# A change to a kernel

A Trainium2 kernel in Tile. Each change is traced through the code before it is run; then its result is given, and at the end why.

## The inputs

From the reference program:

~~~python
D_MODEL = 1024
BATCH = 1
SEQ = 256
DEPTH = 2
CTX_LEN = 256
GRID_W = 64
N_HEADS = 8
N_KV_HEADS = 2
KV_GROUP = N_HEADS // N_KV_HEADS
HEAD_DIM = 128
ATTN_WIDTH = N_HEADS * HEAD_DIM
KV_WIDTH = N_KV_HEADS * HEAD_DIM
ROPE_AXIS_DIM = HEAD_DIM // 2
ROPE_THETA = 10000.0
Q_BLOCK = 128
HYENA_WIDTH = D_MODEL // 2
HYENA_PROJ = 3 * HYENA_WIDTH
SHORT_CONV = 3
FILTER_EMB = 33
FILTER_BANDS = (FILTER_EMB - 1) // 2
FILTER_HIDDEN = 64
FILTER_OUT_GAIN = 0.05
DECAY_TARGET = 1e-2
FAST_DECAY_PCT = 0.3
SLOW_DECAY_PCT = 1.5
N_BRANCHES = 2
GATE_WIDTH = N_BRANCHES * D_MODEL
PROJ_WIDTH = ATTN_WIDTH + 2 * KV_WIDTH + HYENA_PROJ + GATE_WIDTH
PROJ_SPLITS = (ATTN_WIDTH, ATTN_WIDTH + KV_WIDTH, ATTN_WIDTH + 2 * KV_WIDTH,
               ATTN_WIDTH + 2 * KV_WIDTH + HYENA_PROJ)
D_FF = (8 * D_MODEL + 3 * 256 - 1) // (3 * 256) * 256
N_MOD = 6
EPS = 1e-6
DEPTH_2 = 1
MEM_LEN = 256
HEAD_DIM_2 = 64
CONV_CH = D_MODEL // 4
ATTN_HEADS = (3 * D_MODEL // 4) // HEAD_DIM_2
def setup_inputs(seed=0):
    out = dict(first_inputs(seed))
    for name, value in second_inputs(seed + 1).items():
        if name != "x":
            out[name + "_2"] = value
    return out
def setup_inputs(seed=0):
    import zlib
    import numpy as np
    out = dict(_drawn_inputs(seed))
    spreads = {}
    factors = {'q_norm': 8.0,
     'k_norm': 8.0,
     'conv_b': 3.909,
     'mix_norm_g_2': 2.735,
     'conv_dw_b_2': 3.619,
     'conv_ln_g_2': 4.065,
     'conv_ln_b_2': 5.256,
     'conv_out_g_2': 4.342,
     'attn_out_g_2': 4.543,
     'xattn_norm_g_2': 8.0,
     'mem_norm_g_2': 8.0,
     'moe_norm_g_2': 2.698,
     'b_group_2': 4.195,
     'b_router_2': 8.0,
     'final_norm_g_2': 2.848}
    for name, (base, spread) in spreads.items():
        noise = np.random.default_rng([zlib.crc32(name.encode()), seed]).standard_normal(out[name].shape)
        drawn = base * np.exp(spread * noise) if base else spread * noise
        out[name] = jnp.asarray(drawn.astype(out[name].dtype))
    for name, factor in factors.items():
        out[name] = (out[name] * factor).astype(out[name].dtype)
    return out
~~~

## The kernel

This version passes the check below. Parts that the changes do not touch are left out, as marked.

~~~python
import collections
import itertools
import numpy as np
import concourse.bass as bass
import concourse.tile as tile
from concourse import mybir
from concourse.bass import ds
F32 = mybir.dt.float32
F32R = mybir.dt.float32r
BF16 = mybir.dt.bfloat16
I32 = mybir.dt.int32
AF = mybir.ActivationFunctionType
OP = mybir.AluOpType
AX = mybir.AxisListType.X
D = 1024
KC = D // 128
# ... lines 17 to 22 left out
NE = 32
# ... lines 24 to 33 left out
def column_parameters(p):
# ... lines 35 to 42 left out
    for l in range(2):
        add(f"b_mod{l}", _cols(p["b_mod"][l]))
# ... lines 45 to 52 left out
    for i, b in enumerate(("filt_b1", "filt_b2", "filt_b3")):
# ... lines 54 to 62 left out
def shape_tables():
# ... lines 64 to 67 left out
    col = (pos % 64).astype(np.float32)
    ang = np.concatenate([row[:, None] * inv, col[:, None] * inv], axis=1).astype(np.float64)
# ... lines 70 to 88 left out
    t["ident"] = np.eye(128, dtype=np.float32)
# ... lines 90 to 105 left out
def host_arrays(p):
    p = {k: np.asarray(v) for k, v in p.items()}
    a = {}
    fm = lambda x: x.reshape(SEQ, D).T.reshape(KC, 128, SEQ)
    a["xT"] = np.ascontiguousarray(np.concatenate([fm(p["x"]), fm(p["ctx"])], axis=2).transpose(1, 0, 2))
    a["cols"], at = column_parameters(p)
    a["w_mod"] = np.stack([np.ascontiguousarray(
        w.reshape(KC, 128, 3, 2, 1024).transpose(2, 0, 3, 1, 4)) for w in p["w_mod"]])
    for n, src in (("w_in", "w_in"), ("w_oa", "w_o_attn"), ("w_oh", "w_o_hyena"), ("w_out", "w_out"),
                   ("w_gu", "w_gate_up"), ("w_dn", "w_down")):
        a[n] = np.stack([_units(w) for w in p[src]])
    a["filt_w1"] = np.concatenate(list(p["filt_w1"]), axis=1)
    a["filt_w23"] = np.zeros((128, 256), np.float32)
    for i, w in enumerate((p["filt_w2"], p["filt_w3"])):
# ... lines 120 to 128 left out
    for n, src in (("w_out2", "w_out_2"), ("w_xq", "w_xq_2"), ("w_xk", "w_xk_2"), ("w_xv", "w_xv_2"),
                   ("w_xo", "w_xo_2")):
        a[n] = _units(p[src][0])
    wr = np.concatenate([p["w_group_2"][0], p["w_router_2"][0]], axis=1)
    a["w_route"] = np.ascontiguousarray(wr.reshape(KC, 128, 36).transpose(1, 0, 2))
# ... lines 134 to 164 left out
class Timer:
# ... lines 166 to 169 left out
    FIX = {"PE": 0.0, "DVE": 0.06, "ACT": 0.1, "POOL": 0.9, "DMA": 0.0}
    PER = {"DVE": 1.04e-3, "ACT": 0.83e-3, "POOL": 2e-3}
    def __init__(self):
        self.free = dict.fromkeys(self.FIX, 0.0)
        self.wrote, self.read = {}, {}
    def issue(self, engine, op, aps, kw):
        outs = [aps[0]] + ([kw["accum_out"]] if kw.get("accum_out") is not None else [])
        ins = aps[1:] + [v for k, v in kw.items() if k != "accum_out" and isinstance(v, bass.AP)]
        size = max(int(np.prod(a.shape[1:])) for a in aps)
        if op == "dma_start":
            engine = "DMA"
            start, cost = max(self.free["DMA"], self.free["PE"]), int(np.prod(aps[0].shape)) * 4 / 360e3
        else:
            start = self.free[engine]
            if engine == "PE":
# ... lines 185 to 187 left out
                if "tile_position" in kw:
# ... lines 189 to 192 left out
        for a in ins:
            t, e = self.wrote.get(a.name, (0.0, engine))
            start = max(start, t + (self.LAG if e != engine else 0.0))
        for a in outs:
            t, e = self.wrote.get(a.name, (0.0, engine))
            if e != engine:
                start = max(start, t + self.LAG)
            t, e = self.read.get(a.name, (0.0, engine))
# ... lines 201 to 203 left out
        self.free[engine] = end
        late = self.LATE if engine == "DMA" else 0.0
        for a in ins:
            if self.read.get(a.name, (0.0, engine))[0] <= end:
# ... lines 208 to 210 left out
    def there(self, x):
# ... lines 212 to 219 left out
        return self.wrote.get(x.name, (0.0, ""))[0] + self.LAG
class Engine:
    def __init__(self, timer, engine, name):
        self.timer, self.engine, self.name = timer, engine, name
    def __getattr__(self, op):
        fn, timer, name = getattr(self.engine, op), self.timer, self.name
        def call(*args, **kw):
            aps = [a for a in args if isinstance(a, bass.AP)]
            if aps:
                timer.issue(name, op, aps, kw)
# ... lines 230 to 232 left out
class Engines:
    def __init__(self, nc, timer):
        self.tensor = Engine(timer, nc.tensor, "PE")
        self.vector = Engine(timer, nc.vector, "DVE")
        self.scalar = Engine(timer, nc.scalar, "ACT")
        self.gpsimd = Engine(timer, nc.gpsimd, "POOL")
        self.sync = Engine(timer, nc.sync, "DMA")
        self.values_load = nc.values_load
class Stream:
# ... lines 242 to 246 left out
    def load(self):
        net, (key, unit) = self.net, self.order[self.loaded]
        src = net.a[key[0]]
        for i in key[1:]:
            src = src[:, i] if isinstance(i, slice) else src[i]
        if len(src.shape) == 3:
            src = src.rearrange("p k c -> p (k c)")
        n = src.shape[1]
        t = net.u([128, n])
        net.nc.sync.dma_start(t, src)
        self.raw[self.loaded] = t
        self.loaded += 1
    def prepare(self):
# ... lines 260 to 262 left out
        hi, lo = (Part(net.u([128, n], F32R).rearrange("p (k c) -> p k c", c=128)) for _ in range(2))
# ... lines 264 to 266 left out
    def run(self):
        if self.order is None:
            return
        t, n = self.net.timer, len(self.order)
        while self.loaded < min(n, self.pos + self.loads):
            self.load()
        now = t.free["PE"]
        while self.split < min(self.loaded, self.pos + self.splits):
            d = self.split - self.pos
            if t.there(self.raw[self.split]) > max(now, t.free["ACT"]) + self.net.SOON or \
                    d and max(t.free["ACT"], t.free["DVE"]) > now + self.net.EASE:
                break
            self.prepare()
    def get(self, *key, unit=True):
        self.seen.append((key, unit))
        if self.order is None:
            self.pos += 1
            yield ()
            return (Part(Null(), 0), Part(Null(), 0)) if unit else Null()
        i = self.pos
        assert self.order[i] == (key, unit), (self.order[i], key)
        while self.loaded <= i:
            self.load()
        if not unit:
            t = self.raw[i]
            yield (t,)
            self.pos += 1
            self.split = self.pos
            return self.raw.pop(i)
        if i not in self.got:
            yield (self.raw[i],)
        while i not in self.got:
            self.prepare()
        self.pos += 1
        return self.got.pop(i)
class Squares:
    def __init__(self, net, T):
        self.net, self.T, self.acc, self.ps = net, T, None, None
        self.adds, self.sums = 6 * T // 512 - 1, 2 * T // 512 + 1
    def add(self, xs, last=False):
        net = self.net
        for x in xs:
            first = not last and self.acc is None
            t = net.wp.tile([128, 512], F32, name="acc", tag="acc", bufs=1) if first else net.tmp()
            net.nc.scalar.activation(t.rearrange("p (c t) -> p c t", t=self.T), x, AF.Square)
            if first:
                self.acc = t
            else:
                net.defer(lambda t=t: self.sum(t) if last else self.plus(t), t, engine="PE" if last else "DVE")
    def plus(self, t):
        self.net.nc.vector.tensor_add(self.acc, self.acc, t)
        self.adds -= 1
        if self.adds == 0:
            self.net.defer(lambda: self.sum(self.acc), self.acc, engine="PE")
    def sum(self, t):
        first = self.ps is None
        if first:
            self.ps = self.net.ps()[:, :self.T // 128]
        self.sums -= 1
        self.net.token_sums(self.ps, [t[:, c:c + self.T] for c in range(0, 512, self.T)], first, self.sums == 0)
    def all(self):
        net = self.net
        while self.sums and not net.dry:
            net.tick()
            if self.sums and (net.first_pending() < net.timer.free["PE"] + net.GAP or not net.fill()):
                net.force()
        net.flush()
        return self.ps
# ... lines 335 to 340 stand in the diff
    AFTER = 3
    BEFORE = 4
    MORE = 1
    HALVES = 2
    WARM = 24
    GAP = 0.6
    AHEAD = (6, 16, 27, 34, 27, 28)
    def __init__(self, tc, a, at, orders, dbg, stop):
        self.tc, self.a, self.at, self.dbg, self.stop = tc, a, at, dbg, stop
        self.dry = orders is None
        self.timer = Timer()
        self.nc = tc if self.dry else Engines(tc.nc, self.timer)
        self.pending = collections.deque()
        self.fillers, self.bg = [], []
        self.ahead, self.piece, self.todo = 0, collections.deque(), self.pieces()
        o = orders or [None] * 4
        self.W = Stream(self, o[0], 3, 2)
        self.W_mod = Stream(self, o[1], 4)
        self.W_dft = Stream(self, o[2], 1)
        self.W_mem = Stream(self, o[3], 0, 0)
        self.streams = [self.W, self.W_mod, self.W_dft, self.W_mem]
    def u(self, shape, dt=F32):
        return self.wp.tile(shape, dt, name="u", tag="u", bufs=NSLOT)
    def tmp(self, shape=(128, 512), dt=F32):
        return self.wp.tile(list(shape), dt, name="t", tag="t", bufs=NTMP)
    def small(self, n, dt=F32):
        return self.wp.tile([128, n], dt, name="s", tag="s", bufs=24)
    def ps(self, shape=(128, 512), dt=F32):
        return self.pp.tile(list(shape), dt, name="ps", tag="ps", bufs=8)
    def col(self, name, j=0, n=1):
        i = self.at[name] + j
        return self.cols[:, i:i + n]
    def ahead_of(self, n):
        self.W.loads, self.W.splits = n + self.MORE, n
    def defer(self, fn, *deps, engine="DVE"):
        self.pending.append((deps, engine, fn))
    def tick(self):
        t = self.timer
        again = True
        while again:
            again = False
            for _ in range(len(self.pending)):
                deps, engine, fn = self.pending.popleft()
                if all(t.there(d) <= max(t.free["PE"], t.free[engine]) + self.NEAR for d in deps):
# ... lines 385 to 390 left out
        while len(self.piece) < self.ahead and t.free["DMA"] < t.free["PE"] + 2:
            self.pump(len(self.piece) + 1)
    def when(self, entry):
        return max((self.timer.there(d) for d in entry[0]), default=0.0)
# ... lines 395 to 406 left out
    def stall(self, deps):
        return max((self.timer.there(d) for d in deps), default=0.0) - self.timer.free["PE"]
# ... lines 409 to 472 left out
    def divide(self, items, parts=(), then=None):
        for hi, _, src, *f in items:
            self.nc.scalar.activation(hi, src, AF.Copy, scale=f[0] if f else 1.0)
        def rest():
            for hi, lo, src, *f in items:
                if f:
                    self.nc.vector.scalar_tensor_tensor(lo, src, f[0], hi.bitcast(F32), op0=OP.mult, op1=OP.subtract)
                else:
                    self.nc.vector.tensor_sub(lo, src, hi.bitcast(F32))
# ... lines 482 to 485 left out
        t = self.timer
        if not self.dry:
            eta = max(t.there(items[-1][0]), t.free["DVE"]) + 1.1e-3 * sum(int(np.prod(i[0].shape[1:])) for i in items)
# ... lines 489 to 496 left out
    def gemm(self, keys, xs, T=512, n=None, cuts=None, together=False, stream=None):
# ... lines 498 to 501 left out
        outs = [[] for _ in cuts[1:]]
# ... lines 503 to 511 left out
        if together:
            ws = []
            for key in keys:
                ws.append((yield from stream.get(*key)))
            self.ahead_of(self.AFTER)
            for j in range(len(cuts) - 1):
                for k in range(cuts[j], cuts[j + 1]):
# ... lines 519 to 524 left out
                    for i, w in enumerate(ws):
                        one(i, j, k, w, k == cuts[j] and i % m == 0)
        else:
            for i, key in enumerate(keys):
                w = yield from stream.get(*key)
# ... lines 530 to 548 left out
    def tmps(self, T):
        return [self.tmp().rearrange("p (c t) -> p c t", t=T) for _ in range(2 * T // 512)]
# ... lines 551 to 555 left out
    def chunks(self, n, T, pieces=1):
        parts, tiles = [], []
        for _ in range(n // 2):
            if T > SEQ:
                t = [self.u([128, 2, T], F32R) for _ in range(2)]
# ... lines 561 to 567 left out
    def divide_pair(self, parts, tiles, src):
        self.divide([(hi, lo, s) for (hi, lo), s in zip(tiles, src)], parts)
    def transpose(self, out, in_):
        self.nc.tensor.transpose(out, in_, self.ident)
    def token_sums(self, ps, accs, first=True, last=True):
        for n, acc in enumerate(accs):
            for i in range(acc.shape[1] // 128):
                self.nc.tensor.matmul(ps[:, i:i + 1], acc[:, i * 128:(i + 1) * 128], self.ones[:, 0:1],
# ... lines 576 to 579 left out
        self.nc.vector.tensor_scalar(v, ps, mul, add, op0=OP.mult, op1=OP.add)
# ... lines 581 to 588 left out
        ps = self.ps()[:, :accs[0].shape[1] // 128]
        self.token_sums(ps, accs)
        return (yield from self.spread_rms(ps, width, eps))
    def spread_rms(self, ps, width, eps=1e-6):
# ... lines 593 to 598 left out
    def modulated(self, xs, rb, gain, shift, out, streams=(0, 1), early=False):
        nc = self.nc
        T = SEQ * len(streams)
        def product(x):
            ts = self.tmps(T)
            for t, a in zip(ts, self.by_tile(x, T)):
# ... lines 605 to 609 left out
        parts, tiles = self.chunks(KC, T)
        out += parts
        for p, x in enumerate(xs):
            ts = done[p] if early else product(x)
            for c in range(2):
                t = ts[c * len(ts) // 2][:, c % (512 // T), :]
                for i, s in enumerate(streams):
                    o = t[:, i * SEQ:(i + 1) * SEQ]
                    j = 2 * p + c
                    if s or len(streams) == 1 and c:
                        nc.scalar.activation(o, o, AF.Identity, bias=shift(j, s), scale=gain(j, s))
# ... lines 621 to 624 left out
    def norm_gain(self, xs, rb, name, out):
# ... lines 626 to 628 left out
        for p, x in enumerate(xs):
            t = self.tmps(SEQ)[0]
            for c in range(2):
                nc.vector.scalar_tensor_tensor(t[:, c], x[:, c], self.col(name, 2 * p + c), rb, op0=OP.mult,
# ... lines 633 to 635 left out
    def modulation(self, l, grp):
        nc = self.nc
        ps = None
        for k in range(KC):
            if (l, grp) == (0, 0):
                self.W_dft.loads = min(k // 2, 1)
                self.W.loads = 0 if k < 4 else 3
                self.W_mod.loads = 8 if k < 4 else 2 * (KC - k)
            for half in range(2):
                w = yield from self.W_mod.get("w_mod", l, grp, k, half, unit=False)
                if ps is None:
                    ps = self.ps()
                for i in (2 * half, 2 * half + 1):
                    c = i % 2 * 512
                    nc.tensor.matmul(ps[32 * i:32 * i + 32, :], self.cs[:, k, :], w[:, c:c + 512],
                                     start=k == 0, stop=k == KC - 1, tile_position=(0, 32 * i))
                del w
                yield
        t = self.tmp()
        nc.scalar.activation(t, ps, AF.Copy)
        yield (t,)
        pt = self.ps()
        for b in range(4):
            self.transpose(pt[:, b * 128:(b + 1) * 128], t[:, b * 128:(b + 1) * 128])
        src = pt.rearrange("p (b i s) -> p i b s", b=4, i=4)[:, :, :, :2]
        m = self.mod[l][:, grp * 16:(grp + 1) * 16, :].rearrange("p (i b) s -> p i b s", b=4)
        bias = self.col(f"b_mod{l}", grp * 16, 16).rearrange("p (i b) -> p i b", b=4)
# ... lines 663 to 668 stand in the diff
            self.nc.vector.scalar_tensor_tensor(g[:, :, s], self.mod[l][:, m * 8:m * 8 + 8, s], 1.0,
                                                self.col(f"norm_{which}{l}", 0, 8), op0=OP.add, op1=OP.mult)
        return g
    def sin_of(self, ps, i):
        nc = self.nc
        a, n, r = (self.tmp([128, 256]) for _ in range(3))
        nc.vector.tensor_scalar(a, ps, self.col(f"fb{i}"), self.col(f"ff{i}"), op0=OP.add, op1=OP.mult)
        self.reduce_angle(r, a, n)
        out = self.tmp([128, 256])
        nc.scalar.activation(out, r, AF.Sin)
        return out
    def reduce_angle(self, r, a, n):
        nc = self.nc
        magic = 12582912.0
        nc.vector.tensor_scalar(n, a, float(np.float32(1 / (2 * np.pi))), magic, op0=OP.mult, op1=OP.add)
        nc.vector.tensor_scalar(n, n, -magic, None, op0=OP.add)
        rest, cur = 2 * np.pi, a
        for bits in (9, 11, 11, 24):
            e = np.floor(np.log2(abs(rest)))
            q = 2.0 ** (e - bits + 1)
            c = np.round(rest / q) * q
            rest -= c
# ... lines 691 to 694 left out
    def dft_tables(self, which, use, shape, **axes):
        raw = yield from self.W_dft.get("dft", which, unit=False)
# ... lines 697 to 701 left out
    def load_filter(self):
        z, w1 = self.tmp()[:33, :256], self.tmp()[:33, :128]
        w23 = self.tmp()[:, :256]
# ... lines 705 to 707 left out
    def spectra(self, z, w1, w23):
# ... lines 709 to 713 left out
        for i, w in enumerate((w1, w23[:, :128], w23[:, 128:])):
# ... lines 715 to 719 left out
        for l in range(2):
# ... lines 721 to 723 left out
            for t in range(2):
# ... lines 725 to 728 left out
                f, b = self.tmp(), self.tmp()
# ... lines 730 to 735 left out
            del pf, pb
            for ri, src in ((0, hp), (1, hm)):
                self.K[l].append(self.u([128, 2, 512]))
                s = [Part(self.u([128, 2, 512], F32R)) for _ in range(2)]
                for t in range(2):
                    self.divide([(s[t][:, 0], s[t][:, 1], src[:, t])], [s[t]])
                for fb in range(2):
# ... lines 743 to 749 left out
                    nc.scalar.activation(self.K[l][ri][:, fb], ps, AF.Copy, scale=1.0 / 256)
            self.have_filter[l] = True
    def rope(self, ts):
# ... lines 753 to 755 left out
        sh = [self.tmp()[:, :n * SEQ].rearrange("p (c t) -> p c t", c=n) for _ in ts]
        cos, sin = (self.rope_t[:, i:i + 1, :].to_broadcast([128, n, SEQ]) for i in range(2))
        for t, r in zip(ts, sh):
# ... lines 759 to 763 left out
        for t, r in zip(ts, sh):
            nc.vector.tensor_add(t, t, r)
    def kv_proj(self, l, streams, kT, V):
# ... lines 767 to 774 left out
        def unit(c):
            w = yield from self.W.get("w_in", l, 8 + c)
            o = None
            for i, xs in enumerate(streams):
                for k0 in range(0, KC, 4):
                    while len(xs) < KC:
# ... lines 781 to 784 left out
                    for k in range(k0, k0 + 4):
                        for p in (*w, xs[k]):
                            self.need(p)
                        self.mm3(o[:, i * T:(i + 1) * T], w[0][:, k, :], w[1][:, k, :], xs[k][:, 0, :T],
                                 xs[k][:, 1, :T], k == 0, k == KC - 1)
            self.background()
            return o
        def turned(c, t):
            pt = self.ps()
            for i in range(4):
                self.transpose(pt[:, i * 128:(i + 1) * 128], t[:, i * 128:(i + 1) * 128])
            cs = slice(c * 128, (c + 1) * 128)
            self.divide([(vs[i][:, 0, cs], vs[i][:, 1, cs], pt[:, i * 128:(i + 1) * 128]) for i in range(4)], vs)
        def scaled(j):
            cs = self.ps()
            self.token_sums(cs, [sq[j]])
            r = self.rsqrt(cs[:, :4], 4, 1.0 / 128, 1e-6)
# ... lines 802 to 808 left out
        for j in range(2):
            o = yield from unit(j)
            sq.append(self.tmp())
            kg.append(self.tmp().rearrange("p (c t) -> p c t", c=1))
            nc.scalar.activation(sq[j], o, AF.Square)
            nc.scalar.activation(kg[j][:, 0], o, AF.Copy, scale=self.col(f"k_norm{l}"))
            self.defer(lambda j=j: scaled(j), sq[j], engine="PE")
        for c in range(2):
            o = yield from unit(2 + c)
            t = self.tmp()
            nc.scalar.activation(t, o, AF.Copy)
# ... lines 820 to 822 left out
    def q_proj(self, l, h, g, T, Q, R):
# ... lines 824 to 827 left out
        for p in range(2):
# ... lines 829 to 831 left out
            for a, b in zip(sq, pq):
                nc.scalar.activation(a, b, AF.Square)
            for a, b in zip(t, pq):
                nc.scalar.activation(a, b, AF.Copy, scale=self.col(f"q_norm{l}"))
            def sums(sq=sq, hd=hd):
                cs = self.ps()
                for c in range(2):
                    self.token_sums(cs[:, c * n:], [sq[c * len(sq) // 2][:, c % (512 // T)]])
                r = self.rsqrt(cs[:, :2 * n], 2 * n, 1.0, 128 * 1e-6)
# ... lines 841 to 847 left out
    def softmax(self, ps, n, scale):
        nc = self.nc
        m, nb, sm, rs = ([self.small(1) for _ in ps] for _ in range(4))
        P = [Part(self.tmp()) for _ in ps]
        for i, p in enumerate(ps):
            nc.vector.tensor_reduce(m[i], p[:, :n], axis=AX, op=OP.max)
        for i, p in enumerate(ps):
            nc.vector.scalar_tensor_tensor(nb[i], m[i], -1.0, scale[i], op0=OP.mult, op1=OP.mult)
        for i, p in enumerate(ps):
            nc.scalar.activation(P[i][:, :n], p[:, :n], AF.Exp, bias=nb[i], scale=scale[i], accum_out=sm[i])
# ... lines 858 to 861 left out
        for i in range(len(ps)):
            if not self.dry:
                P[i].eta = self.timer.there(sm[i]) + 0.8
            self.defer(lambda i=i: rest(i), sm[i])
        return P
    def times(self, out, x, col):
        t = self.timer.free
        if t["ACT"] < t["DVE"]:
            self.nc.scalar.activation(out, x, AF.Copy, scale=col)
        else:
            self.nc.vector.tensor_scalar(out, x, col, None, op0=OP.mult)
    def attention(self, kT, V, Q, R, units):
        nc = self.nc
        def scores(u, hs):
# ... lines 876 to 879 left out
            ps = [self.ps() for _ in hs]
            for hh, p in zip(hs, ps):
# ... lines 882 to 914 left out
        for u in units + [None]:
# ... lines 916 to 918 left out
            if last:
                v, PP = last
                yield PP
                PT = [turn(PP, kt) for kt in range(2)]
            if u:
                P += yield from score_steps(u, (2, 3))
            if last:
# ... lines 926 to 929 left out
                if v[3] > 2:
                    PT = [turn(PP, kt) for kt in range(2, 4)]
# ... lines 932 to 938 left out
    def short_conv(self, l, ps, c0, out, then=None):
# ... lines 940 to 943 left out
        for p, o, c in each:
            nc.scalar.activation(o, p, AF.Identity, bias=self.col(f"conv_b{l}", c), scale=self.col(f"conv_w1{l}", c))
        def rest():
            for p, o, c in each:
                o = o.rearrange("p (s t) -> p s t", t=SEQ)
                i = p.rearrange("p (s t) -> p s t", t=SEQ)
                nc.vector.scalar_tensor_tensor(o[:, :, 1:], i[:, :, :-1], self.col(f"conv_w0{l}", c), o[:, :, 1:],
                                               op0=OP.mult, op1=OP.add)
                nc.vector.scalar_tensor_tensor(o[:, :, :-1], i[:, :, 1:], self.col(f"conv_w2{l}", c), o[:, :, :-1],
# ... lines 953 to 956 left out
    def hy_vx(self, l, h, T, VX):
        pairs = self.pairs(T)
        for p in range(2):
# ... lines 960 to 962 left out
            def then(vx=vx, t=t, part=part):
# ... lines 964 to 966 left out
                for a, b in zip(self.by_tile(vx, T), t):
# ... lines 968 to 980 left out
            del pv
# ... lines 982 to 990 left out
    def hyena(self, l, T, VX, X0, HY):
# ... lines 992 to 996 left out
        for s in range(T // SEQ):
# ... lines 998 to 1008 left out
            for fb in range(2):
# ... lines 1010 to 1022 left out
                a, b, c, d = (self.tmp() for _ in range(4))
# ... lines 1024 to 1029 left out
                for ri, src in ((0, a), (1, c)):
                    self.divide([(Y[fb, ri][:, 0], Y[fb, ri][:, 1], src)], [Y[fb, ri]])
            ts = slice(s * SEQ, (s + 1) * SEQ)
            Gh, Gl = yield from self.dft_tables(1, 2 + 2 * l + s, "p (b t) -> p b t", b=4)
            for p in range(2):
                ps = None
                for c in range(2):
                    cs = slice((2 * p + c) * 128, (2 * p + c + 1) * 128)
# ... lines 1038 to 1041 left out
                    for fb in range(2):
                        for ri in range(2):
                            y, b = Y[fb, ri], ri * 2 + fb
                            self.need(y)
                            self.mm3(ps[:, c * SEQ:(c + 1) * SEQ], y[:, 0, cs], y[:, 1, cs], Gh[:, b], Gl[:, b],
# ... lines 1047 to 1090 left out
    def residual(self, ps, p, T, gate, then=None):
# ... lines 1092 to 1106 left out
    def ffn(self, l, h, T, then):
# ... lines 1108 to 1148 left out
    def layer(self, l, sums, then, start=()):
        nc = self.nc
        T = 512 if l == 0 else 256
        mod = self.mod[l]
# ... lines 1153 to 1176 left out
        for _ in norm:
# ... lines 1178 to 1184 left out
        self.W_mod.loads = 2
# ... lines 1186 to 1237 left out
        for _ in self.modulated([x[:, :, :T] for x in self.xp], rb, lambda j, s: g2[:, j, s:s + 1],
                                lambda j, s: mod[:, 24 + j, s:s + 1], h, (0, 1)[:T // SEQ]):
# ... lines 1240 to 1337 left out
    def turn_pair(self, ps, out, scale=None):
        t = self.tmps(SEQ)[0]
        self.nc.scalar.activation(t, ps, AF.Copy)
        def one():
            pt = self.ps().rearrange("p (k c) -> p k c", k=2)
# ... lines 1343 to 1352 left out
    def memory_norm(self):
# ... lines 1354 to 1359 left out
        acc = self.tmps(SEQ)[0]
# ... lines 1361 to 1385 left out
        nc.vector.tensor_reduce(m, ps, axis=AX, op=OP.max)
# ... lines 1387 to 1403 left out
    def turn_probs(self, P, o=None):
        self.need(P)
        pt = self.ps().rearrange("p (k q) -> p k q", k=2)
# ... lines 1407 to 1451 left out
    def dilated_attention(self, Q, K, V, A, then):
        nc = self.nc
        P, PT, turned = {}, {}, self.pairs(SEQ)
        for hd in range(HEADS2 + 3):
# ... lines 1456 to 1472 left out
            if hd >= 3:
# ... lines 1474 to 1477 left out
                pt = PT.pop(g)
                v = V[g // 4]
                ps = self.ps()[:, :SEQ]
                cs = slice(64 * (g % 4), 64 * (g % 4) + 64)
# ... lines 1482 to 1487 left out
    def conformer(self, C, out):
# ... lines 1489 to 1503 left out
        pt = self.ps().rearrange("p (i c) -> p i c", i=2)
# ... lines 1505 to 1510 left out
        nc.vector.tensor_reduce(mu, pt, axis=AX, op=OP.add)
# ... lines 1512 to 1536 left out
    def memory_attention(self, Q, O):
        P, PT = {}, {}
        for hd in range(MEM_HEADS + 2):
# ... lines 1540 to 1553 left out
            if hd >= 2:
# ... lines 1555 to 1558 left out
                pt = PT.pop(g)
                v = self.V2[g]
                ps = self.ps().rearrange("p (c q) -> p c q", c=2)
                for c in range(2):
                    cs = slice(128 * c, 128 * c + 128)
# ... lines 1564 to 1569 left out
    def second(self):
# ... lines 1571 to 1625 left out
        def queries():
            if not self.dry:
                self.ahead = self.AHEAD[0]
            for p0, n in ((0, 2), (2, 1), (3, 1)):
# ... lines 1630 to 1632 left out
                pq = yield from self.gemm(keys, hx, T, n=KC, together=n > 1)
# ... lines 1634 to 1660 left out
    def pump(self, n):
        if self.dry:
            return
        for name, e, k in itertools.islice(self.todo, max(0, n - len(self.piece))):
            src = self.a[name][e][k]
            if name != "w2":
                src = src.rearrange("p k c -> p (k c)")
            halves = self.spare.pop(0) if self.spare else None
            if halves is None:
                t = self.u([128, 1024])
                self.nc.sync.dma_start(t, src)
                halves = t[:, :512], t[:, 512:]
            else:
                for i, t in enumerate(halves):
                    self.nc.sync.dma_start(t, src[:, 512 * i:512 * i + 512])
            self.piece.append(halves)
    def start_moe(self):
# ... lines 1678 to 1680 left out
        self.wr = self.tmp()[:, :KC * 36].rearrange("p (k n) -> p k n", k=KC)
# ... lines 1682 to 1685 left out
        bef = self.tmp()
        nc.gpsimd.dma_start(bef[:, :128], a["before"])
        self.tri = self.tmp((128, 512), BF16)[:, :256].rearrange("p (a b) -> p a b", a=2)
        nc.vector.tensor_copy(self.tri[:, 0], bef[:, :128])
        nc.vector.memset(self.tri[:, 1], 1.0)
        nc.vector.tensor_mul(self.wr, self.wr, self.col("moe_norm_g", 0, KC)[:, :, None].to_broadcast([128, KC, 36]))
        self.se = Squares(self, SEQ)
        self.stash = [self.dp.tile([128, 2, SEQ], F32, name=f"stash{p}") for p in range(4)]
        self.acc = None
    def leave(self, p):
        nc = self.nc
        x = self.xs[p]
        self.se.add([x], last=p == 3)
        nc.gpsimd.dma_start(self.stash[p], x)
        def rest():
            if p == 0:
                self.acc = [[self.ps() for _ in range(2)] for _ in range(2)]
# ... lines 1703 to 1707 left out
            for i in range(2):
                for c in range(2):
                    c0 = (2 * (p % 2) + c) * 128
                    nc.tensor.matmul(self.acc[i][p // 2][:, c0:c0 + 128], x[:, c, i * 128:(i + 1) * 128], self.ident,
# ... lines 1712 to 1718 left out
    def route(self):
# ... lines 1720 to 1723 left out
        H = [[self.u([128, 2, 512], F32R) for _ in range(2)] for _ in range(2)]
        for b in range(2):
            for i in range(2):
                nc.scalar.activation(H[i][b][:, 0], self.acc[i][b], AF.Copy, scale=r[:, i:i + 1])
        def low(b, c=slice(None)):
            for i in range(2):
                V.scalar_tensor_tensor(H[i][b][:, 1, c], self.acc[i][b][:, c], r[:, i:i + 1],
                                       H[i][b][:, 0, c].bitcast(F32), op0=OP.mult, op1=OP.subtract)
        pp = self.ps()
        for _ in range(self.WARM):
            nc.tensor.matmul(pp[:, :128], self.ident, self.ident, start=True, stop=True)
# ... lines 1735 to 1751 left out
        m1, sel1, w = best(em, NE, self.ties[:, 4:])
# ... lines 1753 to 1755 left out
        M = self.tmp((128, 512), BF16)[:, :64].rearrange("p (i e) -> p i e", i=2)
# ... lines 1757 to 1766 left out
        OH = [self.u([128, NE, CAP], F32R) for _ in range(2)]
# ... lines 1768 to 1780 left out
        TT(t, m2, m1, op=OP.subtract)
# ... lines 1782 to 1801 left out
    def moe(self):
        nc = self.nc
        self.spare = [tuple(self.tab[:, i:i + 2].rearrange("p a b -> p (a b)") for i in (0, 2))]
        self.spare += [(self.tmp(), self.tmp()) for _ in range(self.HALVES)]
# ... lines 1806 to 1810 left out
        acc = self.acc
# ... lines 1812 to 1815 left out
        def gather(b):
            for k in range(0, KC, 2):
                if b < 2:
                    t = self.tmp().rearrange("p (c s) -> p c s", c=2)
# ... lines 1820 to 1834 left out
                nc.vector.tensor_scalar(X[b, k], ps[:, 0], self.col("moe_norm_g", k), None, op0=OP.mult)
                nc.scalar.activation(X[b, k + 1], ps[:, 1], AF.Copy, scale=self.col("moe_norm_g", k + 1))
                yield
        def rest():
# ... lines 1839 to 1847 left out
            B.extend(self.u([128, 4, SEQ], F32R) for _ in range(2))
# ... lines 1849 to 1867 left out
        for g in range(8):
            pg, pu = self.ps(), self.ps()
            for kq in range(4):
# ... lines 1871 to 1873 left out
                for po in (pg, pu):
                    ws = [self.piece.popleft() for _ in range(4)]
                    for kk in range(2):
                        k = 2 * kq + kk
                        for i in range(4):
                            e = 4 * g + i
                            nc.tensor.matmul(po[32 * i:32 * i + 32], X[g // 2, k][:, e % 8 * CAP:(e % 8 + 1) * CAP],
                                             ws[i][kk], start=k == 0, stop=k == KC - 1,
                                             tile_position=(0, 32 * i))
                    del ws
                    self.pump(self.AHEAD[3 if g == 0 else 4 if g == 1 else 5])
            t = self.tmp()
            nc.scalar.activation(t, pg, AF.Silu)
            nc.vector.tensor_mul(t, t, pu)
            del pg, pu, po
            pt = self.ps()
            for f in range(4):
                self.transpose(pt[:, f * 128:(f + 1) * 128], t[:, f * 128:(f + 1) * 128])
            at = self.tmp().rearrange("p (f s) -> p f s", f=4)
            nc.vector.tensor_copy(at, pt.rearrange("p (f s) -> p f s", f=4))
            if g == 7:
                self.overflow(acc, self.r, self.over, self.count)
            py = [self.ps(), self.ps()]
            for f in range(4):
                ws = [self.piece.popleft() for _ in range(4)]
                for b in range(2):
                    for i in range(4):
                        nc.tensor.matmul(py[b][32 * i:32 * i + 32], at[:, f, 32 * i:32 * i + 32],
                                         ws[i][b], start=f == 0, stop=f == 3,
                                         tile_position=(0, 32 * i))
                del ws
                self.pump(self.AHEAD[4 if g <= 1 else 5])
                for _ in itertools.islice(more, 3):
                    pass
            for b in range(2):
                y = self.u([128, 2, 512], F32R)
                nc.scalar.activation(y[:, 0], py[b], AF.Copy, scale=gs[:, g:g + 1])
                nc.vector.scalar_tensor_tensor(y[:, 1], py[b], gs[:, g:g + 1], y[:, 0].bitcast(F32), op0=OP.mult,
                                               op1=OP.subtract)
                for part, i in ((0, 0), (0, 1), (1, 0), (1, 1)) if b == 0 else ((0, 0), (1, 0), (0, 1), (1, 1)):
                    nc.tensor.matmul(acc[i][b], B[g // 4][:, g % 4, i * 128:(i + 1) * 128], y[:, part],
                                     start=False, stop=False, skip_group_check=True)
        sm = self.small(4)
        o = [self.u([128, 2, 512]) for _ in range(2)]
        for b in range(2):
            for i in range(2):
                t = self.tmp()
                nc.scalar.activation(t, acc[i][b], AF.Square, accum_out=sm[:, 2 * i + b:2 * i + b + 1])
                nc.vector.tensor_mul(o[i][:, b], acc[i][b], gain[0][:, b * 512:(b + 1) * 512])
# ... lines 1923 to 1925 left out
        for i in range(2):
            for b in range(2):
                if b:
                    nc.scalar.activation(o[i][:, b], o[i][:, b], AF.Copy, scale=r[:, i:i + 1])
# ... lines 1930 to 1932 left out
    def overflow(self, acc, r, over, count):
        tc, nc = self.tc, self.nc
        n = nc.values_load(count[0:1, 0:1], min_val=0, max_val=SEQ)
        with tc.If(n > CAP):
            rb = self.ps()[:, :SEQ]
            self.spread(rb, r)
            hfs = [self.u([128, 4, SEQ]) for _ in range(2)]
            hf = [hfs[k // 4][:, k % 4] for k in range(KC)]
            for p in range(4):
                nc.sync.dma_start(hfs[p // 2][:, p % 2 * 2:p % 2 * 2 + 2], self.stash[p])
            for k in range(KC):
                nc.vector.scalar_tensor_tensor(hf[k], hf[k], self.col("moe_norm_g", k), rb,
                                               op0=OP.mult, op1=OP.mult)
            with tc.For_i(0, NE) as e:
                w = {}
                for name in ("w1", "w3", "w2"):
                    w[name] = [self.u([128, 1024]) for _ in range(4)]
                    for q in range(4):
                        src = self.a[name][ds(e, 1), q]
                        if name == "w2":
                            src = src.rearrange("o p c -> p (o c)")
                        else:
                            src = src.rearrange("o p k c -> p (o k c)")
                        nc.sync.dma_start(w[name][q], src)
                col = self.small(2)
                nc.vector.tensor_copy(col.rearrange("p (i o) -> p i o", o=1), over[:, :, ds(e, 1)])
                gate = self.ps()[:, :SEQ]
                self.spread(gate, col)
                gt = self.tmp()[:, :SEQ]
                nc.vector.tensor_copy(gt, gate)
                for f in range(4):
                    ps = [self.ps()[:, :SEQ] for _ in range(2)]
                    for p, name in zip(ps, ("w1", "w3")):
                        for k in range(KC):
                            c0 = k % 2 * 512 + f * 128
                            nc.tensor.matmul(p, w[name][k // 2][:, c0:c0 + 128], hf[k], start=k == 0,
                                             stop=k == KC - 1)
                    t = self.tmp()[:, :SEQ]
# ... lines 1971 to 1973 left out
                    for i in range(2):
                        for b in range(2):
                            nc.tensor.matmul(acc[i][b], t[:, i * 128:(i + 1) * 128],
                                             w["w2"][f][:, b * 512:(b + 1) * 512], start=False, stop=False,
                                             skip_group_check=True)
    def dump_x(self, name):
        for j in range(KC):
            self.dump(f"{name}_{j}", self.xp[j // 2][:, j % 2, :SEQ])
    def dump(self, name, t):
        if self.dbg and name in self.dbg:
            self.flush()
            self.nc.sync.dma_start(self.dbg[name], t)
    def program(self):
        tc, a = self.tc, self.a
        with tc.tile_pool(name="const", bufs=1) as self.cp, tc.tile_pool(name="work", bufs=1) as self.wp, \
                tc.tile_pool(name="psum", bufs=1, space=bass.MemoryType.PSUM) as self.pp, \
                tc.tile_pool(name="dram", bufs=1, space=bass.MemoryType.DRAM) as self.dp, tc.manual_schedule():
            cp, nc = self.cp, self.nc
            filt = self.load_filter()
            self.cols = cp.tile([128, a["cols"].shape[1]], F32, name="cols")
            nc.sync.dma_start(self.cols, a["cols"])
            self.ident = cp.tile([128, 128], F32, name="ident")
            nc.sync.dma_start(self.ident, a["ident"])
            self.load_x()
# ... lines 1998 to 2003 stand in the diff
            nc.vector.memset(self.cs, 0.0)
            nc.scalar.activation(self.cs[:, :, 0], self.col("c", 0, 8), AF.Silu)
            nc.scalar.activation(self.cs[:, :, 1], self.col("c_ctx", 0, 8), AF.Silu)
            self.mod = [cp.tile([128, 48, 2], F32, name=f"mod{l}") for l in range(2)]
            self.K, self.have_filter = [[], []], [False, False]
# ... lines 2009 to 2015 stand in the diff
            self.layer(0, sums[0], self.squares(sums[1], 512), entry(spectra))
            for j in range(KC):
                self.dump(f"L0x{j}", self.xp[j // 2][:, j % 2])
            self.layer(1, sums[1], self.enter)
            for j in range(KC):
                self.dump(f"L1x{j}", self.xp[j // 2][:, j % 2, :SEQ])
            if self.stop == 1:
                return
            self.second()
            if self.stop == 2:
                return
            self.moe()
def trace(tc, aps, at, dbg=None, stop=None):
    order = Net(Null(), {k: Null() for k in aps}, at, None, None, None)
    order.program()
    Net(tc, aps, at, [s.seen for s in order.streams], dbg, stop).program()
def kernel(**inputs):
    import concourse.bacc as bacc
    from concourse.bass_utils import run_bass_kernel_spmd
# ... lines 2035 to 2043 left out
~~~

## The check

Each version is built for the chip and then run in the instruction-level simulator with its race detector on. The run must end, and the outputs must be finite and agree with the reference within bounds. A version can fail by a data race, a semaphore race, a deadlock, NaN or inf, wrong values, a read of memory that it has not written, or a refusal by the build. The simulator fills memory that was never written with NaN and refuses most reads of bytes that still belong to an earlier tile. Tile gives a tile its slot at its first write; tiles of one tag take their slots in the order in which the code first writes them, while other ready work may be reordered; a deadlock over slots is found when the kernel is built.

## Change 1, to the kernel above

~~~diff
--- before.py
+++ after.py
@@ -335,6 +335,7 @@
 class Net:
     TOL = 0.15
     EASE = 1.5
+    BEHIND = 0.5
     PACE = 1.5
     NEAR = 0.1
     SOON = 0.1
@@ -663,6 +664,40 @@
         for s in range(2):
             nc.vector.tensor_add(m[:, :, :, s], src[:, :, :, s], bias)
         yield
+    def modulation_sums(self, l, grp):
+        nc, eng = self.nc, self.nc.vector
+        vectors = (0, 1) if (l, grp) in ((0, 1), (0, 2), (1, 0)) else (0,)
+        for half in range(2):
+            acc = [self.u([128, 1024]) for _ in vectors]
+            for k in range(KC):
+                w = yield from self.W_mod.get("w_mod", l, grp, k, half, unit=False)
+                for s, a in zip(vectors, acc):
+                    c = self.cs[:, k, s:s + 1]
+                    if k == 0:
+                        eng.tensor_scalar(a, w, c, None, op0=OP.mult)
+                    else:
+                        eng.scalar_tensor_tensor(a, w, c, a, op0=OP.mult, op1=OP.add)
+                del w
+                yield (self.timer.free["DVE"] - self.BEHIND,)
+            yield acc
+            ps = self.ps()
+            for i, (s, b) in enumerate((s, b) for s in vectors for b in range(2)):
+                nc.tensor.matmul(ps[32 * i:32 * i + 32, :], self.ones32, acc[s][:, b * 512:(b + 1) * 512],
+                                 start=True, stop=True, tile_position=(0, 32 * i))
+            del acc
+            n = 64 * len(vectors)
+            t = self.tmp()
+            nc.scalar.activation(t[:n], ps[:n], AF.Copy)
+            yield (t,)
+            pt = self.ps()
+            for b in range(4):
+                nc.tensor.transpose(pt[:, b * n:(b + 1) * n], t[:n, b * 128:(b + 1) * 128], self.ident[:n, :n])
+            src = pt[:, :4 * n].rearrange("p (b v i s) -> p v i b s", b=4, v=len(vectors), i=2)
+            m = self.mod[l][:, grp * 16 + half * 8:grp * 16 + half * 8 + 8, :].rearrange("p (i b) s -> p i b s", b=4)
+            bias = self.col(f"b_mod{l}", grp * 16 + half * 8, 8).rearrange("p (i b) -> p i b", b=4)
+            for s in vectors:
+                nc.vector.tensor_add(m[:, :, :, s], src[:, s, :, :, 0], bias)
+            yield
     def gain_columns(self, l, which, m):
         g = self.cp.tile([128, KC, 2], F32, name=f"g{which}{l}")
         for s in range(2):
@@ -1998,6 +2033,8 @@
             self.rope_t = cp.tile([128, 2, SEQ], F32, name="rope_t")
             self.ones = cp.tile([128, 1], F32, name="ones")
             nc.vector.memset(self.ones, 1.0)
+            self.ones32 = cp.tile([128, 32], F32, name="ones32")
+            nc.vector.memset(self.ones32, 1.0)
             self.mhalf = cp.tile([128, 8], F32, name="mhalf")
             nc.vector.memset(self.mhalf, -0.5)
             self.cs = cp.tile([128, KC, 32], F32, name="cs")
@@ -2009,7 +2046,7 @@
             spectra = self.spectra(*filt)
             sums = [Squares(self, 512) for _ in range(2)]
             entry = lambda *gens: [[g, ()] for g in gens]
-            m0, m1 = ([self.modulation(l, g) for g in range(l == 0, 3)] for l in range(2))
+            m0, m1 = ([self.modulation_sums(l, g) for g in range(l == 0, 3)] for l in range(2))
             self.start_second()
             self.before = {(0, 1): entry(*m0), (0, 2): entry(m1[0], self.rotary_tables(), self.memory_norm()),
                            (1, 1): entry(*m1[1:]), (1, 2): []}
~~~

### Trace

1. The diff, in order:
 - `BEHIND = 0.5`: a scheduling constant on `Net`.
 - `modulation_sums`: per (l, grp, half), accumulators of tag `u` ([128,1024] fp32), DVE multiply-adds over 8 chunks, a PE column sum into `ps`, an ACT copy to a `t` tile, PE transposes into `pt`, and a DVE write of `self.mod[l]`.
 - `ones32`: a [128,32] const tile with a memset.
 - `m0, m1` now come from `modulation_sums`, for groups 1 and 2 of layer 0 and groups 0 to 2 of layer 1.

2. Is `ones32` written before it is read? `nc.vector.memset(self.ones32, 1.0)` stands in `program` before `self.layer(0, ...)` starts the generators, and both operands of the new matmul are fp32 in SBUF. It adds 128 bytes per partition. Closed.

3. Does the accumulation compute the right sum? For k=0, `tensor_scalar(a, w, c, None, op0=OP.mult)` gives a = w0*c0 per partition. For k=1, `scalar_tensor_tensor(a, w, c, a, ...)` adds w1*c1, and so on up to k=7. `c = self.cs[:, k, s:s+1]` has s=0 as the `c` column and s=1 as the `c_ctx` column, both filled by the Silu lines. The same-address in-place `a` is elementwise, and Tile adds the waits between consecutive DVE instructions. The cross-partition sum with ones then finishes the dot product over 1024 inputs. Each k writes all 1024 columns, so `a` has no unwritten part.

4. PSUM positions. With two vectors, i runs 0..3 over (s,b) = (0,0),(0,1),(1,0),(1,1). Outputs go to partitions 0-31, 32-63, 64-95, 96-127, 512 fp32 columns each, one bank. Stationary has K=128 and M=32, with `tile_position=(0, 32*i)` equal to the output start. Each is `start=True, stop=True`. The Trainium skill's PSUM page states that the first matmul's flag clears bits only over the quadrants it writes, so four starts in one bank do not disturb each other. With one vector only partitions 0-63 are written, n = 64, and the copy reads `ps[:n]`. No unwritten row is read there.

5. Transposes. For n=128, `t[:128, b*128:(b+1)*128]` gives [128,128] into columns b*128. For n=64, [64,128] with `ident[:64,:64]` gives [128,64] into columns b*64, up to 256. `pt[:, :4*n]` splits as b=4, v, i=2, s=32: 4*2*2*32 = 512 = 4*128, and 4*1*2*32 = 256 = 4*64. Shapes agree.

6. Column indices. The old code put block i (0..3) and b at column grp*16 + 4i + b. The new code puts i in {0,1} at grp*16 + half*8 + 4i + b, and the halves held old i = 2*half and 2*half+1. Identical. `src[:, s, :, :, 0]` is [128,2,4], as are `m[:, :, :, s]` and `bias`. The values written are right.

7. Slots. Each half holds two `u` accumulators (8 KiB per partition) or one, across eight loads that each free after use. Could the `W_mod` loads ahead and the accumulators block each other? Release of `w` needs only the accumulators' first writes, and those follow the load of chunk 0 in code order. `acc` is dropped by `del acc` after the sums. NSLOT and the competing holders are in left-out lines, so the total cannot be formed. Nothing printed forms a cycle.

8. The float in `yield (self.timer.free["DVE"] - self.BEHIND,)` reaches `timer.there(d)` through `stall`. The lines 212 to 219 of `there` are left out, so whether it takes a number is not shown. The tuple itself is well formed, and no failure can rest on it.

9. Which `mod` columns are now left unwritten? `vectors = (0, 1) if (l, grp) in ((0, 1), (0, 2), (1, 0)) else (0,)`. So (1,1) and (1,2) use `(0,)`, and `for s in vectors` writes only s=0. Group (0,0) is not produced by `modulation_sums`; only the old routine treats it specially. Hence `mod[1][:, 16:48, 1]` is written by no instruction. `self.mod = [cp.tile([128, 48, 2], ...)]` is followed by no memset of it. The old `modulation` wrote both, through `for s in range(2): nc.vector.tensor_add(m[:, :, :, s], ...)`.

10. Does anyone read those columns? In layer 1, T=256, and `(0, 1)[:T // SEQ]` gives streams (0,), so `modulated` takes s=0 only for the second norm. That read closes. The gain, however, is `g2[:, j, s:s + 1]`, a [.,KC,2] tile of the form `gain_columns` returns, and that routine is unchanged: `for s in range(2)` with `scalar_tensor_tensor(g[:, :, s], self.mod[l][:, m * 8:m * 8 + 8, s], 1.0, ...)`.

11. Run for the second norm of layer 1. The shift is `mod[:, 24 + j]`, which is vector 3, so the scale beside it is vector 4, m=4, columns 32..39, in group 2 (32..47). Trip s=0 reads `mod[1][:, 32:40, 0]`, written by (1,2). Trip s=1 reads `mod[1][:, 32:40, 1]`, which nothing wrote. The call is among left-out lines, but the printed use of `g2` in layer code common to both layers leaves little room for another source. For the first norm, m=1 reads columns 8..15, group 0, both vectors written; layer 0 is full too.

12. Is the bad read harmless, since `g2[:, :, 1]` is not used in layer 1? The output would not carry it, but the instruction itself reads never-written const bytes, which hold the simulator's NaN. The check counts a read of memory not written, apart from what reaches the output.

13. Weighing. Arithmetic, layout, banks and operand rules hold. The one fault met on every schedule is the s=1 trip of `gain_columns` in layer 1 over `mod[1][:, 32:40, 1]`, a const region no instruction fills. It is expected to be reported as a read of never-written memory. The nearest alternative is the same event reported as a NaN on the way, and a smaller one is a build stop in the unseen `there` or over slots.

Verdict before the run: it reads memory that it has not written, or goes out of bounds (chance of passing: 10 in 100).

### Result

The version read memory that it had not written, or went out of bounds.

~~~text
RuntimeError: Attempt to read data for sbuf tensor mod1_98 (id: 21) accessed memory that's uninitialized
~~~

## Trying a fix

Steps 9 to 11 found this fault. The message's `mod1_98` is `self.mod[1]`, whose columns 16 to 47 of vector 1 stay unwritten, and likely `gain_columns` reads 32 to 39. The repair keeps the saved sums and drops that unused read.

~~~diff
--- before.py
+++ after.py
@@ -701,5 +701,5 @@
     def gain_columns(self, l, which, m):
         g = self.cp.tile([128, KC, 2], F32, name=f"g{which}{l}")
-        for s in range(2):
+        for s in range(2 if l == 0 or m < 2 else 1):
             self.nc.vector.scalar_tensor_tensor(g[:, :, s], self.mod[l][:, m * 8:m * 8 + 8, s], 1.0,
                                                 self.col(f"norm_{which}{l}", 0, 8), op0=OP.add, op1=OP.mult)
~~~

With `l == 1` and `m == 4` only vector 0 is read, and group (1, 2) writes it; `m == 1` keeps both vectors. The new gap is `g[:, :, 1]` of that gain, which the printed `modulated` call skips at T = 256. No slot or byte is added. What remains is a left-out line that reads both vectors of `mod[1]` or of `g2`; the build and layout already got through to the simulator. Chance of passing: 84 in 100.

The patched version passed the check.

The pass confirms that the skipped trip was the refused read; the patched version was not run on a chip. The call's `m` stands in a left-out line, so `m == 4` was inferred, and `m < 2` rests on that. The patch cures the fault: the read is gone, not filled with a stand-in value. It adds no order and gives up no part of the change, only a gain column with no printed use. The printed code shows no second place to mend.

## Why change 1 failed

The deciding rule is the check's own: a version can fail by a read of memory that it has not written, whether or not the result is used. Before the change, `modulation` filled both vectors of every group it produced with `for s in range(2)`, so the same loop bound in `gain_columns` was safe.

On a chip (not run) the stray values would land only in that unused `g[:, :, 1]`, so by the printed code only the checker objects.

The trace in hindsight. Steps 9 to 11 decided it: `vectors` against the unchanged `for s in range(2)`.

One step is false. Step 7: "Release of `w` needs only the accumulators' first writes". That holds for k = 0 alone; for k = 1 to 7 the reads by `scalar_tensor_tensor` must end, two per chunk where both vectors are formed.

Step 11 inferred m = 4 because the call is left out; the patched version, which drops the second trip only for `l == 1` and m of 2 or more, passed, and that agrees. Steps 7 and 8 rested on left-out lines (the slot total, `there`); that the first run reached this read shows the build did not stop on them. Step 13 left open whether the refusal comes at the read or as a NaN; the message gives the read, as step 13 expected first.

To carry over. When a rewritten producer fills fewer columns of a shared table, list every reader of that table and run its loop bounds, including unchanged helpers whose surplus results nobody uses: the checker refuses the read itself.
